# A change to a kernel

A Trainium2 kernel in raw Bass. Each change is traced through the code before it is run; then its result is given, and at the end why.

## The inputs

From the reference program:

~~~python
D_MODEL = 1024
BATCH = 1
SEQ = 256
DEPTH = 2
MEM_TOKENS = 256
HEAD_DIM = 64
MIX_WIDTH = D_MODEL
MEM_HEADS = 4
MEM_WIDTH = MEM_HEADS * HEAD_DIM
MAIN_WIDTH = MIX_WIDTH - MEM_WIDTH
S5_GROUP_DIM = 16
S5_GROUPS = MAIN_WIDTH // S5_GROUP_DIM
S5_STATE = 64
S5_DT_MIN = 0.001
S5_DT_MAX = 0.1
MOBA_HEADS = MAIN_WIDTH // HEAD_DIM
MOBA_KV_HEADS = 4
MOBA_GROUP = MOBA_HEADS // MOBA_KV_HEADS
KV_WIDTH = MOBA_KV_HEADS * HEAD_DIM
MOBA_BLOCK = 256
MOBA_TOP_BLOCKS = 3
MOBA_Q_CHUNK = 16
D_FF_DENSE = 256 * ((8 * D_MODEL // 3 + 255) // 256)
N_EXPERTS = 8
TOP_K = 2
D_FF_EXPERT = 7 * D_MODEL // 2
N_A_LAYERS = DEPTH // 2
RMS_EPS = 1e-6
NEG_INF = -1e30
kernel_name = "yoco_s5_moba_mem_moe_trunk"
~~~

The reference program's inputs, by name, type and shape:

~~~text
x: float32 [1, 256, 1024]
mem: float32 [1, 256, 1024]
l0_mix_norm: float32 [1024]
l0_w_in: float32 [1024, 1024]
l0_s5_lam_re: float32 [48, 64]
l0_s5_lam_im: float32 [48, 64]
l0_s5_log_dt: float32 [48]
l0_s5_b_re: float32 [48, 64, 16]
l0_s5_b_im: float32 [48, 64, 16]
l0_s5_c_re: float32 [48, 16, 64]
l0_s5_c_im: float32 [48, 16, 64]
l0_s5_d: float32 [768]
l0_s5_w_glu: float32 [768, 768]
l0_s5_b_glu: float32 [768]
l0_mem_norm: float32 [1024]
l0_w_mem_k: float32 [1024, 256]
l0_w_mem_v: float32 [1024, 256]
l0_mem_q_gain: float32 [64]
l0_mem_k_gain: float32 [64]
l0_w_out: float32 [1024, 1024]
l0_ffn_norm: float32 [1024]
l0_ffn_w_gate: float32 [1024, 2816]
l0_ffn_w_up: float32 [1024, 2816]
l0_ffn_w_down: float32 [2816, 1024]
kv_norm: float32 [1024]
kv_w_k: float32 [1024, 256]
kv_w_v: float32 [1024, 256]
kv_k_gain: float32 [64]
l1_mix_norm: float32 [1024]
l1_w_in: float32 [1024, 1024]
l1_moba_q_gain: float32 [64]
l1_mem_norm: float32 [1024]
l1_w_mem_k: float32 [1024, 256]
l1_w_mem_v: float32 [1024, 256]
l1_mem_q_gain: float32 [64]
l1_mem_k_gain: float32 [64]
l1_w_out: float32 [1024, 1024]
l1_ffn_norm: float32 [1024]
l1_moe_router: float32 [1024, 8]
l1_moe_w_gate: float32 [8, 1024, 3584]
l1_moe_w_up: float32 [8, 1024, 3584]
l1_moe_w_down: float32 [8, 3584, 1024]
~~~

## The kernel

This version passes the check below. Parts that the changes do not touch are left out, as marked.

~~~python
import math
import numpy as np
import concourse.bass as bass
from concourse import mybir
from contextlib import ExitStack
P = 128
T = 256
TM = T // P
D = 1024
KT = D // P
HD = 64
GROUPS, GDIM, NSTATE = 48, 16, 64
# ... lines 13 to 16 left out
NE, FFE = 8, 3584
CAP = 128
PASSES = -(-T // CAP)
NC_E = FFE // 512
EPS = 1e-6
SCALE = HD ** -0.5
NEG = -1e30
SLOT = 4096
# ... lines 25 to 31 stand in the diff
    fp, f32r, i32 = mybir.dt.float32, mybir.dt.float32r, mybir.dt.int32
    ALU, ACT, AX = mybir.AluOpType, mybir.ActivationFunctionType, mybir.AxisListType
    ctx = ExitStack()
    with ctx:
        ctx.enter_context(nc.allow_non_contiguous_dma(reason="short head gain vectors"))
        sems = {}
        def S(name):
            if name not in sems:
                sems[name] = ctx.enter_context(nc.semaphore(name))
            return sems[name]
        BASE, RING_END, END = -(-nc.sbuf_base // 64) * 64, NSLOT * SLOT, 53200
        ring = nc.alloc_sbuf_tensor_at("ring", [P, RING_END], fp, offset=BASE)
        work = nc.alloc_sbuf_tensor_at("work", [P, END - RING_END], fp, offset=BASE + 4 * RING_END)
        PS = [ctx.enter_context(nc.psum_tensor(f"bank{b}", [P, 512], fp)) for b in range(8)]
        def at(off, *shape, rows=P, row0=0):
            n = int(np.prod(shape))
            assert off >= RING_END or off + n <= RING_END
            v = ring[row0:row0 + rows, off:off + n] if off < RING_END else work[row0:row0 + rows, off - RING_END:off - RING_END + n]
            if len(shape) == 2:
                v = v.rearrange("p (a b) -> p a b", a=shape[0])
            if len(shape) == 3:
                v = v.rearrange("p (a b c) -> p a b c", a=shape[0], b=shape[1])
            return v
        def cut(off, end):
            cur = [off]
            def take(*shape, rows=P):
                n = int(np.prod(shape))
                v = at(cur[0], *shape, rows=rows)
                cur[0] += n
                assert cur[0] <= end, (cur[0], end)
                return v
            return take
        XS = at(28672, TM, D)
        HS0 = 30720
        HS = at(HS0, TM, D)
        HT0 = 32768
        HT = at(HT0, KT, T)
        CT0 = 34816
        CT = at(CT0, KT, T)
        A0, B0, C0 = 36864, 43008, 49152
        take_c = cut(C0, 53200)
# ... lines 73 to 75 left out
        iota = take_c(CAP)
# ... lines 77 to 89 left out
        ROUT = take_c(KT, NE)
        flag = take_c(1).bitcast(i32)
# ... lines 92 to 97 left out
        Ug = at(HT0, GROUPS, CHUNKS)
        VX = at(CT0, 2, PAIRS, CHUNKS)
        stp = at(HT0 + 1536, 2, 2, PAIRS)
        sq0 = at(CT0 + 1536, 512)
        CA = at(A0, 2, PAIRS, P)
        Wt = at(B0, 2, PAIRS, P)
        Kst = at(B0, PAIRS, P, rows=32)
        U4 = at(A0, STEPS, MAIN, rows=CHUNKS)
        U5 = at(A0, GROUPS, P, rows=CHUNKS, row0=CHUNKS)
        Ysb = at(B0, STEPS, PAIRS * GDIM, rows=64)
        Xbd = at(B0 + 3072, 2, PAIRS, 64)
        GT6 = at(32768, 6, T)
        misc = cut(8192, 12288)
# ... lines 111 to 116 left out
        tr = cut(18432, 24576)
# ... lines 118 to 124 left out
        assert 3000 + 1024 <= SLOT
        MEMR = at(CT0, TM, D)
        MT = [at(12288, KT, T), at(14336, KT, T)]
# ... lines 128 to 131 left out
        def hi_lo(name, off, *shape):
            return nc.alloc_sbuf_tensor_at(name, [P, *shape], f32r, offset=BASE + 4 * off)
        HTHL = hi_lo("ht_hl", HT0, 2, KT, T)
        FPART = hi_lo("fpart_hl", A0, NFP, 2, PART)
        HIDHL = hi_lo("hid_hl", B0, 2, 2, 4, T)
        SG0 = at(B0 + 4096, 4, T)
        HID0 = at(B0 + 5120, 4, T)
        PT1, KVR, VKV, kTkv = at(A0, 4, 2 * T), at(A0 + 2048, TM, 256), at(A0 + 2560, TM, 256), at(A0 + 3072, 4, T, rows=HD)
        TRI, ONES = at(A0 + 4096, P), at(A0 + 4224, P)
# ... lines 141 to 155 stand in the diff
        def mkrow(l, m):
            return MKR[:, 2 * l + m]
        M0_HEADS = [(h, kT[0][:, h], vM[0][:, :, h * HD:(h + 1) * HD], 6 + h // 2, h % 2) for h in range(4)]
        A1_HEADS = [(h, kTkv[:, h // 3], VKV[:, :, (h // 3) * HD:(h // 3 + 1) * HD], h // 2, h % 2) for h in range(12)] \
            + [(h, kT[1][:, h - 12], vM[1][:, :, (h - 12) * HD:(h - 11) * HD], h // 2, h % 2) for h in range(12, 16)]
        def cols(name, n0, n, kt=KT):
            return [(lambda s: s[:, 0:kt * n].rearrange("p (k n) -> p k n", k=kt),
                     w[name][:, n0:n0 + n].rearrange("(k p) n -> p k n", p=P))]
        def kv_pair(a, b):
            return [(lambda s: s[:, 0:2048].rearrange("p (k n) -> p k n", k=KT), w[a].rearrange("(k p) n -> p k n", p=P)),
                    (lambda s: s[:, 2048:4096].rearrange("p (k n) -> p k n", k=KT), w[b].rearrange("(k p) n -> p k n", p=P))]
        def rows_of(name, r0, r):
            return [(lambda s: s[:, 0:r // P * D].rearrange("p (k n) -> p k n", n=D),
                     w[name][r0:r0 + r, :].rearrange("(k p) n -> p k n", p=P))]
        FCH = [512] * 5 + [256]
# ... lines 171 to 185 left out
        def slot_of(n):
            return n % 2 if n < 6 else (n - 4) % NSLOT
        filled, need = [0] * NSLOT, []
# ... lines 189 to 191 left out
        items = [("g", 0), ("u", 0)]
        for c in range(1, NC_E):
            items += [("g", c), ("u", c), ("d", c - 1)]
        items += [("d", NC_E - 1)]
        NI = len(items)
        assert NI == 3 * NSLOT
        full = [S(f"slot_full{s}") for s in range(NSLOT)]
        def e_slot(q):
            return slot_of(NA + q)
        def e_need(q):
            s = e_slot(q)
            return filled[s] + 16 * (sum(e_slot(r) == s for r in range(q + 1)))
        bank_full = [S(f"bank_full{b}") for b in range(8)]
# ... lines 205 to 213 stand in the diff
                self.i, self.start = i, start
            def value(self, base, per):
                return self.i * per + (base - self.start * per)
            def count(self, name, k):
                pre, per = TALLY[name]
                return self.i * per + (pre + k)
            def weights(self, base):
                return self.i * (3 * 16) + base
        def unit(pe, key, b, turn=None):
# ... lines 223 to 229 left out
            return PS[b]
        def ready(ins, key):
            ins.then_inc(bank_full[units[key][0]], 1)
        def got(eng, key, turn=None):
            b, n = units[key]
            eng.wait_ge(bank_full[b], n + 1 if turn is None else turn.value(n + 1, PER[b]))
            return PS[b]
        def free(ins, key):
            ins.then_inc(bank_free[units[key][0]], 1)
# ... lines 239 to 249 stand in the diff
                kind, c = ends_bank[n]
                got(eng, (key, "y", 1) if kind == "d" else (key, "gu", c, "gu".index(kind)), turn)
            else:
                eng.wait_ge(S("part_used"), turn.count("part_used", sum(r not in ends_bank for r in range(n + 1))))
        fparts, f_last = [], {}
        for name in NAMES:
            if name[0] in "gud" and name[1:].isdigit():
                c = int(name[1:])
                for j in range(KT * FCH[c] // PART):
# ... lines 259 to 270 left out
        def _(pe):
            mm = nc.tensor.matmul
            st = [0]
            def item(name):
                n = st[0]
                assert NAMES[n] == name, (NAMES[n], name)
                st[0] += 1
                pe.wait_ge(full[slot_of(n)], need[n])
                return at(slot_of(n) * SLOT, SLOT)
# ... lines 280 to 284 left out
            ready(transpose(p[:, 0:G_ROWS], grow, G_ROWS), "gT")
            for m in range(TM):
                pe.wait_ge(S(f"ld_x{m}"), 16)
            for q in range(4):
# ... lines 289 to 292 left out
                ready(last, ("xT0", q))
            def proj_half(name, src, tag, h, banks):
                s = item(name)
                for m in range(TM):
                    p = unit(pe, (tag, h, m), banks[2 * h + m])
                    for k in range(KT):
                        last = mm(p[:, :], lhsT=src[:, k, m * P:(m + 1) * P], rhs=s[:, k * 512:(k + 1) * 512],
                                  start=(k == 0), stop=(k == KT - 1))
                    ready(last, (tag, h, m))
# ... lines 302 to 310 left out
            for q in range(4):
# ... lines 312 to 315 left out
                ready(last, ("memT", q))
            for b, src, key in ((6, cm, "cm"), (7, pw, "pw")):
# ... lines 318 to 323 left out
                ready(last, "q_" + key)
            proj_half("win0b", HT, "win0", 1, (0, 1, 2, 3))
            pe.wait_ge(S("ld_c"), 64)
            for ri in range(2):
# ... lines 328 to 330 left out
                ready(last, ("cT", ri))
# ... lines 332 to 511 left out
            def three(p, xs, ws, start, stop, **kw):
                for q, (a, b) in enumerate(((0, 0), (1, 0), (0, 1))):
                    last = mm(p, lhsT=xs[a], rhs=ws[b], start=start and q == 0, stop=stop and q == 2, **kw)
                return last
            st[0] += len(f_last)
            for n, (kind, c, j) in enumerate(fparts):
# ... lines 518 to 520 left out
                if kind == "d" and j == 0:
                    pe.wait_ge(S("hid_lo"), c + 1)
                    if c == 0:
                        acc = [unit(pe, ("ffn", b), 4 + b) for b in range(4)]
                pe.wait_ge(S("f_lo"), n + 1)
                hl = FPART[:, n % NFP, 0], FPART[:, n % NFP, 1]
                if kind == "d":
                    for m in range(TM):
                        for b in range(2):
                            end = c == len(FCH) - 1 and j == nf - 1
# ... lines 531 to 534 left out
                else:
                    h, kpp = "gu".index(kind), PART // FCH[c]
                    for kk_ in range(kpp):
                        k = j * kpp + kk_
                        for f in range(nf):
                            o = kk_ * FCH[c] + f * P
                            last = three(hp[f][:, h * T:(h + 1) * T], [w_[:, o:o + P] for w_ in hl],
                                         [HTHL[:, x, k] for x in range(2)], h == 0 and k == 0, k == KT - 1,
                                         skip_group_check=True)
                            if h == 1 and k == KT - 1:
                                ready(last, ("h", c, f))
# ... lines 546 to 553 left out
            for m in range(TM):
# ... lines 555 to 557 left out
                ready(last, ("kvT", m))
# ... lines 559 to 561 left out
            for n in range(8):
# ... lines 563 to 567 left out
                ready(last, ("q1T", n))
# ... lines 569 to 590 left out
            for m in range(TM):
                for k in range(KT):
                    last = mm(p[:, m * NE:(m + 1) * NE], lhsT=HT[:, k, m * P:(m + 1) * P], rhs=ROUT[:, k],
                              start=(k == 0), stop=(k == KT - 1), skip_group_check=True)
            ready(last, "router")
# ... lines 596 to 598 left out
            for col, terms in ((0, ((TRI, 0),)), (1, ((ONES, 0), (TRI, 1))), (2, ((ONES, 0), (ONES, 1)))):
                for q, (mat, m) in enumerate(terms):
                    last = mm(p[:, col * NE:(col + 1) * NE], lhsT=mat, rhs=SEL[:, m],
                              start=(q == 0), stop=(q == len(terms) - 1), skip_group_check=True)
            ready(last, "place")
            y_base = [0, 0]
            def gather(turn, key):
                for b in range(2):
                    p = unit(pe, (key, "xg", b), 7 - b, turn)
                    for kk_ in range(4):
                        k = 4 * b + kk_
                        for m in range(TM):
                            last = mm(p[:, kk_ * CAP:(kk_ + 1) * CAP], lhsT=HS[:, m, k * P:(k + 1) * P],
                                      rhs=PICK[:, m], start=(kk_ == 0 and m == 0), stop=(m == TM - 1),
                                      skip_group_check=True)
                    ready(last, (key, "xg", b))
            def scatter(turn, key, bt, n, m):
                if n == 0 and m == 0:
                    for b in range(2):
                        pe.wait_ge(bank_free[4 + b], uses[4 + b] if bt is None else bt.value(y_base[b], 1))
                p = unit(pe, (key, "sc", n, m), 7, bt)
                ready(mm(p[:, :], lhsT=GATE[0:CAP, m * P:(m + 1) * P], rhs=YR[0:CAP, n * 512:(n + 1) * 512],
# ... lines 621 to 632 stand in the diff
                    for f in range(4):
                        last = transpose(p[:, f * CAP:(f + 1) * CAP], HID[0:CAP, f * P:(f + 1) * P], CAP)
                    ready(last, (key, "aT", c))
# ... lines 636 to 663 stand in the diff
                    if n in SC_AT:
                        scatter(turn, key, turn, *SC_AT[n])
                    if n in FLIP_AT:
                        flip(FLIP_AT[n])
                    if n == GT_AT:
                        pe.wait_ge(S("pgate"), turn.count("pgate", 1))
                        p2 = unit(pe, (key, "gt"), 7, turn)
                        for m in range(TM):
                            last = transpose(p2[0:CAP, m * P:(m + 1) * P], PG[:, m])
                        ready(last, (key, "gt"))
                    if n == XG_AT:
                        pe.wait_ge(S("pick"), turn.count("pick", 1))
                        gather(turn, key)
            pe.wait_ge(S("pick"), 1)
            pe.wait_ge(S("rows_f1"), TM)
            gather(None, "first")
            def passes(key, first, end):
                base = list(uses)
                y_base[:] = uses[4:6]
                with pe.Fori(first, end) as i:
                    expert(Turn(i, first), key)
                for b in range(8):
                    assert uses[b] - base[b] == PER[b], (b, uses[b] - base[b])
                    uses[b] = base[b] + PER[b] * (end - first)
                for n, m in SC_AT.values():
                    scatter(Turn(end, first), (key, "end"), None, n, m)
            passes("main", 0, NE)
            pe.wait_ge(S("flag"), 1)
            over = pe.value_load(flag[0:1, 0:1], min_val=0, max_val=1)
            with pe.If(over > 0):
                pe.wait_ge(S("gate_zero"), 1)
                passes("over", NE, PASSES * NE)
        @block.sync
        def _(sp):
            def used(n):
                if NAMES[n] in f_last:
                    f_free(sp, f_last[NAMES[n]])
                else:
# ... lines 702 to 708 stand in the diff
            for m in range(TM):
                sp.dma_start(XS[:, m], w["x"][0, m * P:(m + 1) * P, :]).then_inc(S(f"ld_x{m}"), 16)
            sp.wait_ge(S("ld_gains"), 16 * 8)
            def load(dst, src, sem):
                sp.dma_start(dst, src).then_inc(S(sem), 16)
            for n in range(NA):
# ... lines 715 to 718 left out
                else:
                    if n >= 6:
                        got(sp, ("yT", 2))
# ... lines 722 to 726 left out
                if n == 1:
                    for m in range(TM):
                        sp.dma_start(MEMR[:, m], w["mem"][0, m * P:(m + 1) * P, :]).then_inc(S(f"ld_mem{m}"), 16)
# ... lines 730 to 740 left out
                if NAMES[n] == "memkv1":
                    for h in range(2):
                        for m in range(TM):
                            read_out(sp, ("win0", h, m))
                    for s in range(STEPS):
                        for m in range(TM):
                            sp.dma_start(U4[m * 16:(m + 1) * 16, s], HS[s:P:STEPS, m, 0:MAIN]).then_inc(S(f"u_step{s}"), 16)
                if NAMES[n] == "glub":
                    sp.wait_ge(S("kst_d"), 1)
                    sp.wait_ge(S("tm_zero"), 1)
                    Tv = Tm.rearrange("p (g j) c -> p g j c", g=2)
                    for s in range(STEPS):
                        for g2 in range(2):
                            sp.dma_start(Tv[s * GDIM:(s + 1) * GDIM, g2, :, s * GDIM:P],
                                          Kst[g2 * GDIM:(g2 + 1) * GDIM, :, 0:P - s * GDIM]).then_inc(S("tm"), 16)
            def load_expert(e, q):
                kind, c = items[q]
                slot = at(e_slot(q) * SLOT, SLOT)
                if kind == "d":
                    src = w["l1_moe_w_down"][bass.ds(e, 1), c * 512:(c + 1) * 512, :].rearrange("e (k p) n -> p (e k) n", p=P)
                    sp.dma_start(slot.rearrange("p (k n) -> p k n", n=D), src).then_inc(full[e_slot(q)], 16)
                else:
                    src = w["l1_moe_w_gate" if kind == "g" else "l1_moe_w_up"][bass.ds(e, 1), :, c * 512:(c + 1) * 512] \
                        .rearrange("e (k p) n -> p (e k) n", p=P)
                    sp.dma_start(slot.rearrange("p (k n) -> p k n", n=512), src).then_inc(full[e_slot(q)], 16)
            EARLY = 2
            for q in range(NSLOT):
                used(max(n for n in range(NA) if slot_of(n) == e_slot(q)))
                load_expert(0, q)
            def rest(turn, i, key):
                for q in range(NSLOT, NI):
                    e_used(turn, q - NSLOT, key)
                    load_expert(i % NE, q)
            def first_items(turn, i, lo, hi, key):
                for q in range(lo, hi):
                    e_used(turn, NI - NSLOT + q, key)
                    load_expert((i + 1) % NE, q)
            def passes(key, first, end):
                with sp.Fori(first, end - 1) as i:
                    rest(Turn(i, first), i, key)
                    first_items(Turn(i, first), i, 0, NSLOT, key)
                rest(Turn(end - 1, first), end - 1, key)
                first_items(Turn(end - 1, first), end - 1, 0, EARLY, key)
            passes("main", 0, NE)
            sp.wait_ge(S("flag"), 1)
            over = sp.value_load(flag[0:1, 0:1], min_val=0, max_val=1)
            with sp.If(over > 0):
                first_items(Turn(NE - 1, 0), NE - 1, EARLY, NSLOT, "main")
                passes("over", NE, PASSES * NE)
            sp.wait_ge(S("x_final"), 1)
            sp.dma_start(out[0].rearrange("(m p) n -> p m n", p=P), XS).then_inc(S("stored"), 16)
            sp.wait_ge(S("stored"), 16)
        @block.gpsimd
        def _(pool):
# ... lines 795 to 800 left out
            g.iota(iota, pattern=[[1, CAP]], base=0, channel_multiplier=0, allow_small_or_imprecise_dtypes=True).then_inc(S("iota"), 1)
# ... lines 802 to 810 left out
            root("x0", 2, ss[:, 2:4], rs[:, 2:4], D)
            root("mem", 2, ss[:, 0:2], rs[:, 0:2], D)
# ... lines 813 to 825 left out
            complex_sums(Wt, "w", 0, (ALU.subtract, ALU.add))
# ... lines 827 to 835 left out
            complex_sums(CA, "ca", 12, (ALU.add, ALU.subtract))
# ... lines 837 to 845 left out
            root("f0", 2, ss[:, 0:2], rs[:, 0:2], D)
            root("kv", 2, ss[:, 2:4], rs[:, 2:4], D)
# ... lines 848 to 851 left out
            g.affine_select(out=TRI, in_=TRI, compare_op=ALU.is_gt, fill=0.0, base=0,
                            pattern=[[1, P]], channel_multiplier=-1).then_inc(S("tri"), 1)
            g.affine_select(out=MSK, in_=MSK, compare_op=ALU.is_ge, fill=NEG, base=0,
                            pattern=[[-1, P]], channel_multiplier=1).then_inc(S("tri"), 1)
# ... lines 856 to 878 stand in the diff
            def load(dst, src, sem):
                act.dma_start(dst, src).then_inc(S(sem), 16)
            load(lam_r.rearrange("j (g p) -> j g p", g=2), w["l0_s5_lam_re"].rearrange("(g j) p -> j g p", g=2), "ld_lam")
            load(lam_i.rearrange("j (g p) -> j g p", g=2), w["l0_s5_lam_im"].rearrange("(g j) p -> j g p", g=2), "ld_lam")
# ... lines 883 to 887 left out
            def square(src, tag, col, ld=None):
                for m in range(TM):
                    if ld:
                        act.wait_ge(S(f"{ld}{m}"), 16)
                    ac((at(12288, TM, D) if src is MEMR else HS)[:, m], src[:, m], ACT.Square,
                       accum_out=ss[:, col + m:col + m + 1]).then_inc(S("ss_" + tag), 1)
            def scale_rows(src, tag, col, done):
                act.wait_ge(S("rs_" + tag), 1)
                for m in range(TM):
                    ac(HS[:, m], src[:, m], ACT.Copy, scale=rs[:, col + m:col + m + 1]).then_inc(S(done), 1)
# ... lines 898 to 907 left out
            free(ac(gT, p[:, 0:G_ROWS], ACT.Copy), "gT")
            read_out(act, "gT")
            def gains_out(key, q, outs):
                p = got(act, (key, q))
                for dst, row in outs:
                    for a in range(2):
                        k = 2 * q + a
                        last = ac(dst[:, k], p[:, a * T:(a + 1) * T], ACT.Copy, scale=gT[:, row + k:row + k + 1])
                free(last, (key, q))
# ... lines 917 to 919 left out
            def kv_out(tag, col, rows, vals):
                for m in range(TM):
                    p = got(act, (tag, m))
                    ac(rows(m), p[:, 0:256], ACT.Copy, scale=rs[:, col + m:col + m + 1])
                    free(ac(vals(m), p[:, 256:512], ACT.Copy, scale=rs[:, col + m:col + m + 1]), (tag, m))
            act.wait_ge(S("rs_mem"), 1)
            act.wait_ge(S("rs_x0"), 1)
            def win0_out(h):
                for m in range(TM):
                    p = got(act, ("win0", h, m))
                    free(ac(HS[:, m, h * 512:(h + 1) * 512], p[:, :], ACT.Copy, scale=rs[:, 2 + m:3 + m]), ("win0", h, m))
# ... lines 931 to 934 left out
            for ri in range(2):
                p = got(act, ("cT", ri))
                free(ac(cT[:, ri], p[:, 0:PAIRS * GDIM], ACT.Copy, scale=1.0 if ri == 0 else -1.0), ("cT", ri))
            for s in range(0, STEPS, 2):
                act.wait_ge(S(f"u_step{s}"), 32)
                ac(U5[:, :, s * GDIM:(s + 1) * GDIM], U4[:, s].rearrange("p (g i) -> p g i", i=GDIM), ACT.Copy).then_inc(S("u5_act"), 1)
            kv_out("mkv0", 0, lambda m: mkrow(0, m), lambda m: vM[0][:, m])
            for n in range(3):
                p = got(act, ("Ug", n))
                free(ac(Ug[:, n * 16:(n + 1) * 16], p[:, :].rearrange("p (a c) -> p a c", a=16), ACT.Copy), ("Ug", n))
            kv_out("mkv1", 0, lambda m: mkrow(1, m), lambda m: vM[1][:, m])
            for n in range(12):
                p = got(act, ("Bm", n))
                ri, jq = n // 6, n % 6
                free(ac(Bm[:, ri, jq * 4:jq * 4 + 4], p[:, :].rearrange("p (a c) -> p a c", a=4), ACT.Copy), ("Bm", n))
            for n in range(3):
# ... lines 951 to 953 left out
                free(ac(dst, src, ACT.Copy), ("V", n))
            for jq in range(6):
                p = got(act, ("K", jq))
                free(ac(Kst[:, jq * 4:jq * 4 + 4], p[0:32, :].rearrange("p (a c) -> p a c", a=4), ACT.Copy), ("K", jq))
# ... lines 958 to 968 left out
            for g2 in range(2):
                ac(Xbd[g2 * 64:(g2 + 1) * 64, 1, :, g2 * 32 + 1:g2 * 32 + 32], VX[g2 * 64:(g2 + 1) * 64, 1, :, 0:31],
                   ACT.Copy).then_inc(S("xbd"), 1)
# ... lines 972 to 995 left out
            for n in range(1, 6, 2):
                p = got(act, ("Y", n))
                free(ac(Ysb[:, :, n * 64:(n + 1) * 64].rearrange("p k (a o) -> p k a o", a=4),
                        p[0:64, :].rearrange("p (a k o) -> p k a o", a=4, k=STEPS), ACT.Copy), ("Y", n))
            for n in range(3):
# ... lines 1001 to 1004 left out
                free(last, ("yT", n))
            for n in range(6):
# ... lines 1007 to 1009 left out
                free(ac(SIG[:, n % 2], p[:, 0:T], ACT.Sigmoid, bias=gT[:, G_BGLU + n:G_BGLU + n + 1]), ("glu", n))
# ... lines 1011 to 1021 left out
            def f_hi(n):
                kind, c, j = fparts[n]
                it = NAMES.index(f"{kind}{c}")
                if j == 0:
                    act.wait_ge(full[slot_of(it)], need[it])
                if n >= NFP:
                    f_free(act, n - NFP)
                ac(FPART[:, n % NFP, 0], at(slot_of(it) * SLOT + j * PART, PART), ACT.Copy).then_inc(S("f_hi"), 1)
# ... lines 1030 to 1036 left out
            for q in range(4):
                p = got(act, ("Tf0", q))
                for a in range(2):
                    k = 2 * q + a
                    last = ac(HTHL[:, 0, k], p[:, a * T:(a + 1) * T], ACT.Copy, scale=gT[:, G_FFN0 + k:G_FFN0 + k + 1])
                last.then_inc(S("ht_hi"), 1)
            for n in range(NFP, len(fparts) + NFP):
                if n < len(fparts):
                    f_hi(n)
                kind, c, j = fparts[n - NFP + 1] if n - NFP + 1 < len(fparts) else ("", 0, 0)
                if n - NFP + 1 in f_bank and kind == "u":
# ... lines 1048 to 1050 left out
                if n - NFP in f_bank and fparts[n - NFP][0] == "u":
# ... lines 1052 to 1055 left out
                    ac(HIDHL[:, c % 2, 0, 0:nf], HID0[:, 0:nf], ACT.Copy).then_inc(S("hid_hi"), 1)
# ... lines 1057 to 1060 left out
            for h in range(2):
                for m in range(TM):
                    p = got(act, ("win1", h, m))
                    free(ac(HS[:, m, h * 512:(h + 1) * 512], p[:, :], ACT.Copy, scale=rs[:, 2 + m:3 + m]), ("win1", h, m))
            for m in range(TM):
                p = got(act, ("kvT", m))
                free(ac(kTkv[:, :, m * P:(m + 1) * P], p[0:HD, :].rearrange("p (h t) -> p h t", h=4), ACT.Copy,
                        scale=gp[:, 2:3]), ("kvT", m))
            for n in range(1, 8, 2):
                p = got(act, ("q1T", n))
                free(ac(QT1[:, (n // 2) * 4:(n // 2) * 4 + 4, (n % 2) * P:(n % 2 + 1) * P],
                        p[0:HD, :].rearrange("p (h t) -> p h t", h=4), ACT.Copy), ("q1T", n))
# ... lines 1073 to 1075 left out
            for n in range(ng):
                pt_out("a1", n, PT1, lambda h: h < 12)
                if n + 2 < ng:
                    softmax("a1", n + 2, PB1, lambda h: h < 12, A1_HEADS)
# ... lines 1080 to 1092 stand in the diff
                    for a in range(4):
                        k = 4 * b + a
                        last = ac(XG[:, 0, k], p[:, a * CAP:(a + 1) * CAP], ACT.Copy, scale=gT[:, G_FFN1 + k:G_FFN1 + k + 1])
                    last.then_inc(S("hi_small"), 1)
# ... lines 1097 to 1113 stand in the diff
                    if k == XG_AT:
                        xg_out(turn, key)
                    if k == NPT - 1:
# ... lines 1117 to 1125 stand in the diff
            passes("main", 0, NE)
            act.wait_ge(S("flag"), 1)
            over = act.value_load(flag[0:1, 0:1], min_val=0, max_val=1)
            with act.If(over > 0):
                passes("over", NE, PASSES * NE)
        @block.vector
        def _(dve):
# ... lines 1133 to 1179 left out
            link(tt(t1, t1, t2, ALU.subtract))
            link(tt(fi, t1, zi, ALU.mult))
            def cmul(dr, di, ar, ai_, br, bi, n):
# ... lines 1183 to 1186 left out
                link(tt(dr, w0, w1, ALU.subtract))
# ... lines 1188 to 1319 left out
            def residual(keys):
                for h, m, key in keys:
                    p = got(dve, key)
                    x = XS[:, m, h * 512:(h + 1) * 512]
                    free(tt(x, x, p[:, :], ALU.add), key)
            def cols_out(tag, outs):
                for q in (0, 2):
# ... lines 1327 to 1331 left out
                    free(last, ("T" + tag, q))
            def f_lo(n):
                kind, c, j = fparts[n]
                it = NAMES.index(f"{kind}{c}")
                dve.wait_ge(S("f_hi"), n + 1)
                tt(FPART[:, n % NFP, 1], at(slot_of(it) * SLOT + j * PART, PART), FPART[:, n % NFP, 0].bitcast(fp),
                   ALU.subtract).then_inc(S("f_lo"), 1)
# ... lines 1339 to 1341 left out
            for q in range(4):
                dve.wait_ge(S("ht_hi"), q + 1)
                p = PS[units[("Tf0", q)][0]]
                for a in range(2):
                    k = 2 * q + a
                    last = v.scalar_tensor_tensor(HTHL[:, 1, k], p[:, a * T:(a + 1) * T], gT[:, G_FFN0 + k:G_FFN0 + k + 1],
                                                  HTHL[:, 0, k].bitcast(fp), ALU.mult, ALU.subtract)
                free(last, ("Tf0", q))
            n_sg = 0
            for n in range(NFP, len(fparts) + NFP):
                if n < len(fparts):
                    f_lo(n)
                if n - NFP + 1 in f_bank and n - NFP + 1 < len(fparts) and fparts[n - NFP + 1][0] == "u":
# ... lines 1355 to 1357 left out
                    for f in range(FCH[c] // P):
                        n_sg += 1
                        dve.wait_ge(S("sg0"), n_sg)
                        free(tt(HID0[:, f], SG0[:, f], PS[units[("h", c, f)][0]][:, T:2 * T], ALU.mult), ("h", c, f))
                if n - NFP in f_bank and fparts[n - NFP][0] == "u":
# ... lines 1363 to 1365 left out
                    tt(HIDHL[:, c % 2, 1, 0:nf], HID0[:, 0:nf], HIDHL[:, c % 2, 0, 0:nf].bitcast(fp),
                       ALU.subtract).then_inc(S("hid_lo"), 1)
# ... lines 1368 to 1376 left out
            for n in range(0, 8, 2):
                p = got(dve, ("q1T", n))
                free(v.tensor_copy(QT1[:, (n // 2) * 4:(n // 2) * 4 + 4, (n % 2) * P:(n % 2 + 1) * P],
# ... lines 1380 to 1396 left out
            v.memset(GATE, 0.0)
            link(v.memset(LOWER, 0.0))
            for e in range(1, NE):
                last = v.memset(LOWER[:, e, 0:e], 1.0)
# ... lines 1401 to 1406 stand in the diff
                last = tsc(LG[:, m], p[:, m * NE:(m + 1) * NE], rs[:, m:m + 1], None, ALU.mult)
            free(last, "router")
            read_out(dve, "router")
            for m in range(TM):
                me = LG[:, m].unsqueeze(2).to_broadcast([P, NE, NE])
                ot = LG[:, m].unsqueeze(1).to_broadcast([P, NE, NE])
# ... lines 1413 to 1418 left out
            link(v.tensor_reduce(out=vt[:, 0:2], in_=LG, axis=AX.X, op=ALU.max))
            tt(LG, LG, vt[:, 0:2].unsqueeze(2).to_broadcast([P, TM, NE]), ALU.subtract).then_inc(S("rt_d"), 1)
            dve.wait_ge(S("rt_e"), 1)
            link(tt(EX, EX, SEL, ALU.mult))
            link(v.tensor_reduce(out=vt[:, 2:4], in_=EX, axis=AX.X, op=ALU.add))
            link(v.reciprocal(vt[:, 4:6], vt[:, 2:4]))
            for r in range(PASSES):
                last = tt(GW[:, :, r * NE:(r + 1) * NE], EX, vt[:, 4:6].unsqueeze(2).to_broadcast([P, TM, NE]), ALU.mult)
            link(last)
            p = got(dve, "place")
            link(tsc(POS0, p[:, 0:TM * NE].rearrange("p (m e) -> p m e", m=TM), 1.0, None, ALU.add))
            link(tt(POS0, POS0, SEL, ALU.mult))
            link(v.memset(POS, -1.0))
            for r in range(PASSES):
                last = tsc(POS[:, :, r * NE:(r + 1) * NE], POS0, -1.0 - CAP * r, None, ALU.add)
            link(last)
            free(v.tensor_reduce(out=vt[:, 6:7], in_=p[:, 2 * NE:3 * NE], axis=AX.X, op=ALU.max), "place")
            read_out(dve, "place")
            tsc(flag, vt[:, 6:7], CAP + 0.5, None, ALU.is_gt).then_inc(S("flag"), 1)
            def pick(i):
# ... lines 1439 to 1449 stand in the diff
                    p = PS[7 - b]
                    for a in range(4):
                        k = 4 * b + a
                        last = v.scalar_tensor_tensor(XG[:, 1, k], p[:, a * CAP:(a + 1) * CAP], gT[:, G_FFN1 + k:G_FFN1 + k + 1],
                                                      XG[:, 0, k].bitcast(fp), ALU.mult, ALU.subtract)
                    free(last, (key, "xg", b))
            def x_add(turn, key, bt, n, m):
                p = got(dve, (key, "sc", n, m), bt)
                x = XS[:, m, n * 512:(n + 1) * 512]
                free(tt(x, x, p[:, :], ALU.add), (key, "sc", n, m))
# ... lines 1460 to 1471 stand in the diff
                    if k in SC_AT:
# ... lines 1473 to 1486 stand in the diff
                    if k == NPT - 1:
                        p = got(dve, (key, "y", 0), turn)
# ... lines 1489 to 1499 stand in the diff
                for n, m in SC_AT.values():
                    x_add(Turn(end, first), (key, "end"), None, n, m)
            passes("main", 0, NE)
            dve.wait_ge(S("flag"), 1)
            over = dve.value_load(flag[0:1, 0:1], min_val=0, max_val=1)
            with dve.If(over > 0):
                v.memset(GATE, 0.0).then_inc(S("gate_zero"), 1)
                passes("over", NE, PASSES * NE)
            v.memset(vt[:, 8:9], 0.0).then_inc(S("x_final"), 1)
# ... lines 1509 to 1514 left out
def kernel(**inputs):
# ... lines 1516 to 1521 left out
    for name in _INS:
        a = _np.ascontiguousarray(inputs[name])
        arrays["in_" + name] = a
        w[name] = nc.dram_tensor("in_" + name, a.shape, _mybir.dt.from_np(a.dtype), kind="ExternalInput").ap()
    out = nc.dram_tensor("out_x", (1, T, D), _mybir.dt.float32, kind="ExternalOutput").ap()
# ... lines 1527 to 1529 left out
~~~

## The check

Each version is built for the chip and then run in the instruction-level simulator with its race detector on. The run must end, and the outputs must be finite and agree with the reference within bounds. A version can fail by a data race, a semaphore race, a deadlock, NaN or inf, wrong values, a read of memory that it has not written, or a refusal by the build. The simulator fills memory that was never written with NaN and refuses most reads of bytes that still belong to an earlier tile.

## Change 1, to the kernel above

~~~diff
--- before.py
+++ after.py
@@ -25,7 +25,8 @@
 NSLOT = 7
 PART = SLOT // 4
 NFP = 3
-NPART = 6
+HALF = SLOT // 2
+NH = 6
 G_MIX0, G_MEM0, G_FFN0, G_KV, G_MIX1, G_MEM1, G_FFN1, G_BGLU = (8 * n for n in range(8))
 G_ROWS = 8 * 7 + 6
 def trunk(nc, w, out):
@@ -141,15 +142,21 @@
         MSK = at(A0 + 5120, P)
         QT1, PB1 = at(B0, 16, T, rows=HD), at(B0 + 4096, 4, 2 * T)
         sq1 = at(B0 + 4096, 2 * D)
-        PART_HL = hi_lo("part_hl", HT0, NPART, 2, PART)
+        HI = hi_lo("w_hi", HT0, NH, HALF)
+        LO = [hi_lo(f"w_lo{n}", n * SLOT, SLOT) for n in range(NSLOT)]
         XG = hi_lo("xg_hl", C0, 2, KT, CAP)
-        AT = hi_lo("at_hl", C0 + 2 * KT * CAP, 2, 4, CAP)
-        mo = cut(HT0 + NPART * 2 * PART, B0 + 6144)
+        AT0 = hi_lo("at0_hl", C0 + 2 * KT * CAP, 2, 4, CAP)
+        mo0 = HT0 + NH * HALF
+        mo = cut(mo0, B0 + 6144)
         PICK, PG, HID, YR, GATE, SG1 = mo(TM, CAP), mo(TM, CAP), mo(512), mo(D), mo(T), mo(512)
+        POS, GW = mo(TM, PASSES * NE + 1), mo(TM, PASSES * NE)
+        vt = mo(14)
+        AT1 = hi_lo("at1_hl", mo0 + 2896, 2, 4, CAP)
         LG, SEL, RNK, EX, POS0 = (mo(TM, NE) for _ in range(5))
         CMP, CMP2, LOWER = mo(NE, NE), mo(NE, NE), mo(NE, NE)
-        POS, GW = mo(TM, PASSES * NE + 1), mo(TM, PASSES * NE)
-        vt = mo(16)
+        AT = (AT0, AT1)
+        def w_hi(n):
+            return HI[:, (n + 1) % NH]
         def q_scale(tag, h):
             return hrs[:, 16:24].rearrange("p (m h) -> p m h", m=TM)[:, :, h] if tag == "m0" else \
                 hrs[:, 8:40].rearrange("p (m h) -> p m h", m=TM)[:, :, h]
@@ -205,9 +212,10 @@
         bank_free = [S(f"bank_free{b}") for b in range(8)]
         uses, units = [0] * 8, {}
         PER = [4, 4, 3, 3, 1, 1, NC_E + 1, 6]
-        NPT = 4 * NI
-        ends_bank = {4 * q + 3: items[q] for q in range(NI) if items[q][0] != "d" or items[q][1] == NC_E - 1}
-        TALLY = {"pick": (1, 1), "pgate": (0, 1), "hi": (0, NPT), "lo_dve": (0, 3 * NI), "lo_pool": (0, NI),
+        NPT = 2 * NI
+        assert NPT % NH == 0
+        ends_bank = {2 * q + 1: items[q] for q in range(NI) if items[q][0] != "d" or items[q][1] == NC_E - 1}
+        TALLY = {"pick": (1, 1), "pgate": (0, 1), "hi": (0, NPT), "lo": (0, NPT),
                  "part_used": (0, NPT - len(ends_bank)), "hi_small": (2, NC_E + 2)}
         class Turn:
             def __init__(self, i, start):
@@ -239,11 +247,11 @@
         def read_out(eng, key, turn=None):
             b, n = units[key]
             eng.wait_ge(bank_free[b], n + 1 if turn is None else turn.value(n + 1, PER[b]))
-        FLIP_AT = {4 * items.index(("g", c + 1)): c for c in range(NC_E - 1)}
-        FLIP_AT[4 * items.index(("d", NC_E - 2)) + 3] = NC_E - 1
-        SC_AT = {8 + 2 * r: (r // TM, r % TM) for r in range(2 * TM)}
-        GT_AT = 4 * items.index(("g", 3)) + 1
-        XG_AT = 4 * items.index(("d", NC_E - 2)) + 3
+        FLIP_AT = {2 * items.index(("g", c + 1)): c for c in range(NC_E - 1)}
+        FLIP_AT[2 * items.index(("d", NC_E - 2))] = NC_E - 1
+        SC_AT = {4 + r: (r // TM, r % TM) for r in range(2 * TM)}
+        GT_AT = 2 * items.index(("g", 3))
+        XG_AT = 2 * items.index(("d", NC_E - 2)) + 1
         LEAD = 3
         def part_free(eng, n, turn, key):
             if n in ends_bank:
@@ -621,12 +629,8 @@
                          start=True, stop=True), (key, "sc", n, m))
             def expert(turn, key):
                 def part(n):
-                    q, j = n // 4, n % 4
-                    if j < 3:
-                        pe.wait_ge(S("lo_dve"), turn.count("lo_dve", 3 * q + j + 1))
-                    else:
-                        pe.wait_ge(S("lo_pool"), turn.count("lo_pool", q + 1))
-                    return PART_HL[:, n % NPART, 0], PART_HL[:, n % NPART, 1]
+                    pe.wait_ge(S("lo"), turn.count("lo", n + 1))
+                    return w_hi(n), LO[e_slot(n // 2)][:, n % 2 * HALF:(n % 2 + 1) * HALF]
                 def flip(c):
                     read_out(pe, (key, "gu", c, 1), turn)
                     p = unit(pe, (key, "aT", c), 6, turn)
@@ -636,28 +640,30 @@
                 for b in range(2):
                     pe.wait_ge(bank_free[6 + b], turn.value(uses[6 + b], PER[6 + b]))
                 for n in range(NPT):
-                    (kind, c), j = items[n // 4], n % 4
+                    (kind, c), j = items[n // 2], n % 2
                     if kind == "d":
                         if j == 0:
                             read_out(pe, (key, "aT", c), turn)
                             if c == 0:
                                 acc = [unit(pe, (key, "y", b), 4 + b, turn) for b in range(2)]
                         hl = part(n)
-                        for b in range(2):
-                            last = three(acc[b][0:CAP, :], (AT[:, 0, j], AT[:, 1, j]),
-                                         [w_[:, b * 512:(b + 1) * 512] for w_ in hl],
-                                         c == 0 and j == 0, c == NC_E - 1 and j == 3)
-                            if c == NC_E - 1 and j == 3:
-                                ready(last, (key, "y", b))
+                        for f in (2 * j, 2 * j + 1):
+                            for b in range(2):
+                                o = f % 2 * D + b * 512
+                                last = three(acc[b][0:CAP, :], (AT[c % 2][:, 0, f], AT[c % 2][:, 1, f]),
+                                             [w_[:, o:o + 512] for w_ in hl],
+                                             c == 0 and f == 0, c == NC_E - 1 and f == 3)
+                                if c == NC_E - 1 and f == 3:
+                                    ready(last, (key, "y", b))
                     else:
                         if j == 0:
                             p = unit(pe, (key, "gu", c, "gu".index(kind)), 2 * (c % 2) + "gu".index(kind), turn)
                         hl = part(n)
-                        for a in range(2):
-                            k = 2 * j + a
+                        for a in range(4):
+                            k = 4 * j + a
                             last = three(p[0:CAP, :], (XG[:, 0, k], XG[:, 1, k]),
                                          [w_[:, a * 512:(a + 1) * 512] for w_ in hl], k == 0, k == KT - 1)
-                        if j == 3:
+                        if j == 1:
                             ready(last, (key, "gu", c, "gu".index(kind)))
                     if n not in ends_bank:
                         last.then_inc(S("part_used"), 1)
@@ -702,7 +708,7 @@
                     b, use = item_done[NAMES[n]]
                     sp.wait_ge(bank_full[b], use + 1)
             def e_used(turn, q, key):
-                part_free(sp, 4 * q + 3, turn, key)
+                part_free(sp, 2 * q + 1, turn, key)
             def load_static(n):
                 for dst, src in stream[n][1]:
                     sp.dma_start(dst(at(slot_of(n) * SLOT, SLOT)), src).then_inc(full[slot_of(n)], 16)
@@ -856,23 +862,6 @@
             root("kvh", 1, hss[:, 0:8], hrs[:, 0:8], HD)
             root("q1", 1, hss[:, 8:40], hrs[:, 8:40], HD)
             root("f1", 2, ss[:, 0:2], rs[:, 0:2], D)
-            def lo(turn, q):
-                n = 4 * q + 3
-                pool.wait_ge(S("hi"), turn.count("hi", n + 1))
-                b = n % NPART
-                g.tensor_tensor(PART_HL[:, b, 1], at(e_slot(q) * SLOT + 3 * PART, PART), PART_HL[:, b, 0].bitcast(fp),
-                                ALU.subtract).then_inc(S("lo_pool"), 1)
-            lo(Turn(0, 0), 0)
-            def passes(first, end):
-                with pool.Fori(first, end) as i:
-                    for q in range(1, NI):
-                        lo(Turn(i, first), q)
-                    lo(Turn(i + 1, first), 0)
-            passes(0, NE)
-            pool.wait_ge(S("flag"), 1)
-            over = pool.value_load(flag[0:1, 0:1], min_val=0, max_val=1)
-            with pool.If(over > 0):
-                passes(NE, PASSES * NE)
         @block.scalar
         def _(act):
             ac = nc.scalar.activation
@@ -1080,13 +1069,15 @@
             norm("f1", 0, [("wout1", h, m) for h in range(2) for m in range(TM)], rows=False)
             cols_out("f1", [(HT, G_FFN1)])
             scale_rows(XS, "f1", 0, "rows_f1")
+            def hi(n, q_turn):
+                q, j = n // 2, n % 2
+                if j == 0:
+                    act.wait_ge(full[e_slot(q)], q_turn.weights(e_need(q)))
+                ac(w_hi(n), at(e_slot(q) * SLOT + j * HALF, HALF), ACT.Copy).then_inc(S("hi"), 1)
+            for n in range(3):
+                hi(n, Turn(0, 0))
             act.wait_ge(S("rt_d"), 1)
             ac(EX, LG, ACT.Exp).then_inc(S("rt_e"), 1)
-            def hi(turn, n, q_turn):
-                q, j = n // 4, n % 4
-                if j == 0:
-                    act.wait_ge(full[e_slot(q)], q_turn.weights(e_need(q)))
-                ac(PART_HL[:, n % NPART, 0], at(e_slot(q) * SLOT + j * PART, PART), ACT.Copy).then_inc(S("hi"), 1)
             def xg_out(turn, key):
                 for b in range(2):
                     p = got(act, (key, "xg", b), turn)
@@ -1097,17 +1088,17 @@
             def expert(turn, key):
                 later = Turn(turn.i + 1, turn.start)
                 for s in range(NPT):
-                    n = s + NPART
+                    n = s + NH
                     part_free(act, s, turn, key)
-                    hi(turn, n % NPT, turn if n < NPT else later)
+                    hi(n % NPT, turn if n < NPT else later)
                     k = n - LEAD
-                    if k < NPT and k % 4 == 3 and items[k // 4][0] == "g":
-                        c = items[k // 4][1]
+                    if k < NPT and k % 2 == 1 and items[k // 2][0] == "g":
+                        c = items[k // 2][1]
                         p = got(act, (key, "gu", c, 0), turn)
                         free(ac(SG1[0:CAP], p[0:CAP, :], ACT.Silu), (key, "gu", c, 0))
                     if k in FLIP_AT:
                         p = got(act, (key, "aT", FLIP_AT[k]), turn)
-                        ac(AT[:, 0].rearrange("p f t -> p (f t)"), p[:, 0:4 * CAP], ACT.Copy).then_inc(S("hi_small"), 1)
+                        ac(AT[FLIP_AT[k] % 2][:, 0].rearrange("p f t -> p (f t)"), p[:, 0:4 * CAP], ACT.Copy).then_inc(S("hi_small"), 1)
                     if k == GT_AT:
                         p = got(act, (key, "gt"), turn)
                         free(ac(GATE[0:CAP], p[0:CAP, 0:T], ACT.Copy), (key, "gt"))
@@ -1117,9 +1108,10 @@
                         p = got(act, (key, "y", 1), turn)
                         free(ac(YR[0:CAP, 512:1024], p[0:CAP, :], ACT.Copy), (key, "y", 1))
             got(act, "place")
-            for n in range(NPART):
-                hi(None, n, Turn(0, 0))
+            hi(3, Turn(0, 0))
             xg_out(None, "first")
+            for n in range(4, NH):
+                hi(n, Turn(0, 0))
             def passes(key, first, end):
                 with act.Fori(first, end) as i:
                     expert(Turn(i, first), key)
@@ -1401,6 +1393,13 @@
             link(last)
             residual([(h, m, ("wout1", h, m)) for h in range(2) for m in range(TM)])
             cols_out("f1", [(HT, G_FFN1)])
+            def lo(turn, n):
+                q, j = n // 2, n % 2
+                dve.wait_ge(S("hi"), turn.count("hi", n + 1))
+                tt(LO[e_slot(q)][:, j * HALF:(j + 1) * HALF], at(e_slot(q) * SLOT + j * HALF, HALF), w_hi(n).bitcast(fp),
+                   ALU.subtract).then_inc(S("lo"), 1)
+            for n in range(2):
+                lo(Turn(0, 0), n)
             p = got(dve, "router")
             dve.wait_ge(S("rs_f1"), 1)
             for m in range(TM):
@@ -1439,11 +1438,6 @@
                 for m in range(TM):
                     last = tsc(PICK[:, m], iota, POS[:, m, bass.ds(i, 1)], None, ALU.is_equal)
                 last.then_inc(S("pick"), 1)
-            def lo(turn, n):
-                q, j, b = n // 4, n % 4, n % NPART
-                dve.wait_ge(S("hi"), turn.count("hi", n + 1))
-                tt(PART_HL[:, b, 1], at(e_slot(q) * SLOT + j * PART, PART), PART_HL[:, b, 0].bitcast(fp),
-                   ALU.subtract).then_inc(S("lo_dve"), 1)
             def xg_out(turn, key):
                 for b in range(2):
                     dve.wait_ge(S("hi_small"), b + 1 if turn is None else turn.count("hi_small", NC_E + b + 1))
@@ -1460,12 +1454,11 @@
             def expert(turn, key):
                 later = Turn(turn.i + 1, turn.start)
                 for s in range(NPT):
-                    n = s + NPART
-                    if n % 4 < 3:
-                        lo(turn if n < NPT else later, n % NPT)
+                    n = s + NH
+                    lo(turn if n < NPT else later, n % NPT)
                     k = n - LEAD
-                    if k < NPT and k % 4 == 3 and items[k // 4][0] == "u":
-                        c = items[k // 4][1]
+                    if k < NPT and k % 2 == 1 and items[k // 2][0] == "u":
+                        c = items[k // 2][1]
                         p = got(dve, (key, "gu", c, 1), turn)
                         read_out(dve, (key, "gu", c, 0), turn)
                         free(tt(HID[0:CAP], SG1[0:CAP], p[0:CAP, :], ALU.mult), (key, "gu", c, 1))
@@ -1473,14 +1466,15 @@
                         x_add(turn, key, turn, *SC_AT[k])
                     if k in FLIP_AT:
                         dve.wait_ge(S("hi_small"), turn.count("hi_small", FLIP_AT[k] + 1))
-                        free(tt(AT[:, 1].rearrange("p f t -> p (f t)"), PS[6][:, 0:4 * CAP],
-                                AT[:, 0].rearrange("p f t -> p (f t)").bitcast(fp), ALU.subtract), (key, "aT", FLIP_AT[k]))
-                    if k == GT_AT - 8:
+                        a_hl = AT[FLIP_AT[k] % 2]
+                        free(tt(a_hl[:, 1].rearrange("p f t -> p (f t)"), PS[6][:, 0:4 * CAP],
+                                a_hl[:, 0].rearrange("p f t -> p (f t)").bitcast(fp), ALU.subtract), (key, "aT", FLIP_AT[k]))
+                    if k == GT_AT - 4:
                         dve.wait_ge(S("pick"), turn.count("pick", 0))
                         for m in range(TM):
                             last = tsc(PG[:, m], PICK[:, m], GW[:, m, bass.ds(turn.i, 1)], None, ALU.mult)
                         last.then_inc(S("pgate"), 1)
-                    if k == GT_AT + 8:
+                    if k == GT_AT + 4:
                         pick(turn.i + 1)
                     if k == XG_AT:
                         xg_out(turn, key)
@@ -1489,11 +1483,10 @@
                         free(v.tensor_copy(YR[0:CAP, 0:512], p[0:CAP, :]), (key, "y", 0))
             dve.wait_ge(S("iota"), 1)
             pick(0)
-            for n in range(NPART):
-                if n % 4 < 3:
-                    lo(Turn(0, 0), n)
-                if n == 2:
-                    xg_out(None, "first")
+            lo(Turn(0, 0), 2)
+            xg_out(None, "first")
+            for n in range(3, NH):
+                lo(Turn(0, 0), n)
             def passes(key, first, end):
                 with dve.Fori(first, end) as i:
                     expert(Turn(i, first), key)
~~~

### Trace

1. Hunks in order.
   - Constants: NPART goes; HALF = 2048 and NH = 6 come in.
   - Buffers: PART_HL becomes HI (six halves from HT0). LO is seven f32r views laid over the weight slots. AT splits into AT0 and AT1. POS, GW and vt move; vt shrinks to 14; AT1 lies over LG..LOWER.
   - Tallies: NPT = 2·NI = 42; "lo_dve" and "lo_pool" merge into "lo".
   - Positions: FLIP_AT, SC_AT, GT_AT and XG_AT are rescaled. The next line, `LEAD = 3`, is context.
   - PE: parts are halves, four k or two f each; AT is picked by c % 2.
   - SP: e_used waits on part 2q+1. `EARLY = 2` is not in the diff.
   - Pool: its lo loop and the flag branch go.
   - ACT: hi(0..2) move before Exp; hi(3), xg_out, hi(4..5) follow "place"; the loop uses NH.
   - DVE: lo(0..1) come before the router, lo(2), xg_out, lo(3..5) after pick(0); the loop does every part.

2. Space. HI covers 32768 to 32768 + 12288 = 45056 = mo0. PICK 256, PG 256, HID 512, YR 1024, GATE 256 and SG1 512 make 2816. With PASSES = 2, POS is 34 and GW 32; vt 14 brings 2896, the literal used for AT1. AT1 takes 1024 words and ends at 48976, below 49152. The five (TM, NE) tiles (80) and three (NE, NE) tiles (192) end at 48224. Printed uses of vt reach column 8; left-out lines cannot be checked.

3. Does AT1 destroy router data still in use? AT1 is first written at flip 1 inside expert. That lies behind gather, which waits `pe.wait_ge(S("pick"), 1)`. DVE's pick(0) comes after its uses of LG, SEL, EX and POS0, and PE's reads of SEL precede gather in its stream. Nothing is lost.

4. Do early hi writes overwrite live tiles? `HI[:, (n + 1) % NH]` sends n = 0, 1, 2 to 34816–40960: CT, PT1, and KVR/VKV/kTkv. ACT issues them after scale_rows has waited for rs_f1, behind the wout1 residual, so attention has finished. n = 3 takes 40960–43008 (TRI, ONES, MSK), after `got(act, "place")`, whose matmuls read TRI and ONES. n = 4 takes the start of QT1. n = 5 takes HT, read by the router matmul before place. The rotation protects HT.

5. In-place lo. DVE waits hi ≥ n+1, reads the slot and w_hi(n), and writes the same slot bytes as f32r. ACT's read is therefore over. PE waits lo ≥ n+1. SP refills only after part 2q+1 is used, which implies both earlier steps. VectorE reads two SBUF inputs starting at partition 0, so no quadrant mismatch arises. Order and operands hold.

6. Startup waits. DVE lo(0), lo(1) need hi 1 and 2, which ACT issues before its own rt_d wait. lo(2) needs hi 3. DVE's first xg_out needs hi_small, which ACT posts after hi(3). lo(3..5) then need hi 4 to 6. This part has no cycle.

7. First loop trip: which k values does the body visit? Both ACT and DVE compute `n = s + NH` and `k = n - LEAD`, so k = s + 3, from 3 upward. Items are g0 (parts 0, 1), u0 (2, 3), g1 (4, 5), u1 (6, 7), d0 (8, 9). The Silu test is `k % 2 == 1 and items[k // 2][0] == "g"`. For g0 it holds only at k = 1. At s = 0, k is already 3 and items[1] is u0. Previously g0 ended at part 3 and k = 3 caught it. Is k = 1 reached elsewhere? At the end of a trip k runs to 44, but `k < NPT` stops it; it does not wrap. No printed prologue runs that Silu. So ACT never evacuates (key, "gu", 0, 0).

8. Who needs that evacuation? DVE at s = 0 executes lo(6), then k = 3 is u0's end: `got(dve, (key, "gu", 0, 1))` passes once PE has done part 3; then `read_out(dve, (key, "gu", 0, 0), turn)` waits for bank_free[0] to exceed its count before this unit by one. That increment is the `free(ac(SG1[0:CAP], ...))` just shown to be skipped.

9. Could a later free of bank 0 satisfy it? The next unit on bank 0 is g2 (2·(2 % 2) = 0), item 5, whose Silu is at k = 11, ACT step s = 8, and needs g2's matmuls on PE. PE reaches FLIP_AT[4] = 0 after part 4, and flip(0) begins `read_out(pe, (key, "gu", c, 1), turn)`, waiting for the free that DVE posts after the blocked wait. PE stops there. ACT at s = 1 has k = 4, in FLIP_AT, and waits for aT from PE. SP then lacks used parts. DVE, PE and ACT are stuck on expert 0 on every schedule.

10. Remaining place: the look-ahead at the end. In the last trip s = 36..41 give n % 42 = 0..5, which are items 0, 1 and 2. With 84 quarter parts, 0..5 touched only items 0 and 1, matching `EARLY = 2`. Now hi(4) waits full[e_slot(2)] for filled + 16·25, while SP has posted 24 loads there: 1 + 7·3 + 2. Item 2 is loaded only under the flag, and the over pass ends with the same EARLY shortage. This is a second permanent wait, at the end.

11. AT double buffering: flip 6 at part 2·index(d5) writes AT0 while d5 reads AT1; d4, the prior reader of AT0, precedes g6 in PE's stream. With pool's lo gone, its waits on hi and flag go with it, and its output moves to DVE under "lo". Neither adds a fault.

12. Ranking: the skipped g0 Silu comes first, in expert 0, on every schedule; the EARLY shortage would hang the last expert even without it. No certain race or build refusal was found ahead of them. The forecast is a hang in the first expert, with DVE waiting on bank_free[0].

Verdict before the run: it deadlocks (chance of passing: 3 in 100).

### Result

The version deadlocked.

~~~text
DeadlockException: Deadlock detected!
simulate(): machine quiescent with 7 timeline(s) still parked — deadlock:
  Core 0: PE waits for DVE, DVE waits for ACT, ACT waits for PE.
  The program has branches, so an instruction said to be still to come may never run.
  Core 0: PE is stuck at I-2966 (EventSemaphore, just before kernel.py:289): bank_free1 (Sem116) is 25 and must be >= 26. DVE I-7479 (TensorTensor, kernel.py:1464) would add 1, but DVE is stuck at it; 7 more instructions would add to it.
  Core 0: DVE is stuck at I-7479 (TensorTensor, kernel.py:1464): bank_free0 (Sem115) is 25 and must be >= 26. ACT I-5871 (Activation, kernel.py:1098) would add 1, but comes 23 instructions after I-5829, where ACT is stuck; 5 more instructions would add to it.
  Core 0: ACT is stuck at I-5829 (Activation, kernel.py:1101): bank_full6 (Sem113) is 20 and must be >= 21. PE I-2970 (Matmult, kernel.py:289) would add 1, but comes 4 instructions after I-2966, where PE is stuck; 15 more instructions would add to it.
  Core 0: PL is stuck at I-8148 (EventSemaphore, just after kernel.py:816): barrier_Pool_Activation_PE_DVE_SP_gather (Sem96) is 0 and must be >= 4. SP I-8145 (Drain, just after kernel.py:797) would add 1, but comes 144 instructions after I-4659, where SP is stuck; 3 more instructions would add to it.
  Core 0: SP is stuck at I-4659 (DMACopy, kernel.py:771): bank_full2 (Sem109) is 22 and must be >= 23. PE I-2985 (Matmult, kernel.py:522) would add 1, but comes 17 instructions after I-2966, where PE is stuck; 5 more instructions would add to it.
~~~

## Trying a fix

Steps 7 to 9 found this: DVE I-7479 needs bank_free0 at 26, has 25, because the g0 Silu at k = 1 is skipped; PE's bank_free1 and ACT's bank_full6 waits follow. The body must begin at k = 1. Step 10's item 2 load is mended too.

~~~diff
--- before.py
+++ after.py
@@ -253,5 +253,5 @@
         GT_AT = 2 * items.index(("g", 3))
         XG_AT = 2 * items.index(("d", NC_E - 2)) + 1
-        LEAD = 3
+        LEAD = 5
         def part_free(eng, n, turn, key):
             if n in ends_bank:
@@ -770,5 +770,5 @@
                         .rearrange("e (k p) n -> p (e k) n", p=P)
                     sp.dma_start(slot.rearrange("p (k n) -> p k n", n=512), src).then_inc(full[e_slot(q)], 16)
-            EARLY = 2
+            EARLY = 3
             for q in range(NSLOT):
                 used(max(n for n in range(NA) if slot_of(n) == e_slot(q)))
~~~

With LEAD = 5 both bodies visit k = 1 to 42, which holds every Silu, flip, scatter and the part 41 copy. Event k then waits only for parts up to k and hi(k + 5), so no cycle appears. EARLY = 3 supplies items 0 to 2 for the six-half look-ahead, and the over branch resumes at item 3. The remaining risk is a race in left-out code or moved buffers that the deadlock hid. Chance of passing: 87 in 100.

The patched version passed the check.

The run confirms the two edits together: the first expert and the last look-ahead now get through, with no race reported. That the body must begin at k = 1 was too strict: it must begin at k = 1 or earlier, so `LEAD = 6` would also reach the g0 Silu, though it was not run. `EARLY = 3` was never tested alone, so that hunk rests on the count in step 10; the patched version was not run on a chip. The patch cures the fault and keeps the halves and the six-half look-ahead. It gives up some earliness: event k now follows hi(k + 5) instead of hi(k + 3).

## Why change 1 failed

The rule comes from the code: the first k, which is NH - LEAD, must not exceed the first item's last part. The kernel before the change kept it with `LEAD = 3`, because with four parts per item k = 3 was exactly g0's end. At the other end, `LEAD` must not exceed NH, or the last k falls short of part NPT - 1 and its copies. The second rule is that `EARLY` must cover every item that the look-ahead touches; six quarter parts touched two items, six halves touch three.

A chip would hang as well; the Trainium skill's page on debugging hangs names unsatisfiable semaphore waits as a cause (not run there).

The trace in hindsight. Steps 7 to 9 decided it, and they hold: the first run stopped in the first expert on the ring that they name.

Step 10's second fault is sound by recount: 1 + 7·3 + 2 = 24 loads against 25 needed for item 2. The first run stopped before it, and the patched version loads item 2 with `EARLY = 3`, so no run shows that fault alone. Step 2's remark on vt rests partly on left-out lines.

To carry over. When a software-pipelined loop changes its parts per item, recompute the first and last index that each trailing test visits and how many items the look-ahead touches, and check lead and prefetch constants left unchanged against both.
